# A change to a kernel

A Trainium2 kernel in raw Bass. Each change is traced through the code before it is run; then its result is given, and at the end why.

## The inputs

From the reference program:

~~~python
D_MODEL = 1024
BATCH = 1
SEQ = 512
DEPTH = 1
CHUNK = 64
N_MEM = 256
EPS = 1e-6
A_HEADS = 16
A_KV_HEADS = 2
A_HEAD_DIM = 64
A_GROUP = A_HEADS // A_KV_HEADS
WINDOW = 128
WIN_CHUNKS = WINDOW // CHUNK
KEY_SPAN = WIN_CHUNKS * CHUNK
REL_BUCKETS = 32
REL_MAX_DIST = WINDOW
X_HEADS = 4
X_HEAD_DIM = 128
POOL_WINDOWS = (2, 4, 8, 16)
POOL_GROUPS = len(POOL_WINDOWS)
POOL_GROUP_DIM = 128
POOL_WIDTH = POOL_GROUPS * POOL_GROUP_DIM
N_BRANCH = 3
D_FF = -(-8 * D_MODEL // 768) * 256
A_Q = A_HEADS * A_HEAD_DIM
A_KV = A_KV_HEADS * A_HEAD_DIM
X_Q = X_HEADS * X_HEAD_DIM
IN_COLS = A_Q + 2 * A_KV + X_Q + POOL_WIDTH + N_BRANCH * D_MODEL
kernel_name = "hybrid_swa_sink_pool_memxattn_block"
_drawn_inputs = setup_inputs
def setup_inputs(seed: int = 0) -> dict:
    key = jax.random.key(seed)
    ks = jax.random.split(key, 24)
    f32 = jnp.float32
    def nrm(k, shape, fan_in):
        return jax.random.normal(k, shape, f32) * (fan_in ** -0.5)
    def gain(k, shape):
        return jnp.ones(shape, f32) + 0.02 * jax.random.normal(k, shape, f32)
    L = DEPTH
    return {
        "x": jax.random.normal(ks[0], (BATCH, SEQ, D_MODEL), f32),
        "mem": jax.random.normal(ks[1], (BATCH, N_MEM, D_MODEL), f32),
        "norm_mix_pre": gain(ks[2], (L, D_MODEL)),
        "norm_mix_post": gain(ks[3], (L, D_MODEL)),
        "norm_mem": gain(ks[4], (L, D_MODEL)),
        "w_in": nrm(ks[5], (L, D_MODEL, IN_COLS), D_MODEL),
        "rel_bias": 0.1 * jax.random.normal(ks[6], (REL_BUCKETS, A_HEADS), f32),
        "attn_sinks": 0.5 * jax.random.normal(ks[7], (L, A_HEADS), f32),
        "w_mem_kv": nrm(ks[8], (L, D_MODEL, 2 * X_Q), D_MODEL),
        "w_pool_map": nrm(ks[9], (L, POOL_GROUPS, POOL_GROUP_DIM, POOL_GROUP_DIM), POOL_GROUP_DIM),
        "pool_scale": gain(ks[10], (L, POOL_WIDTH)),
        "w_branch_a": nrm(ks[11], (L, A_Q, D_MODEL), A_Q),
        "w_branch_x": nrm(ks[12], (L, X_Q, D_MODEL), X_Q),
        "w_branch_p": nrm(ks[13], (L, POOL_WIDTH, D_MODEL), POOL_WIDTH),
        "w_out": nrm(ks[14], (L, D_MODEL, D_MODEL), D_MODEL),
        "norm_ffn_pre": gain(ks[15], (L, D_MODEL)),
        "norm_ffn_post": gain(ks[16], (L, D_MODEL)),
        "w_ffn_gate": nrm(ks[17], (L, D_MODEL, D_FF), D_MODEL),
        "w_ffn_up": nrm(ks[18], (L, D_MODEL, D_FF), D_MODEL),
        "w_ffn_down": nrm(ks[19], (L, D_FF, D_MODEL), D_FF),
    }
def setup_inputs(seed=0):
    import zlib
    import numpy as np
    out = dict(_drawn_inputs(seed))
    spreads = {}
    factors = {'norm_mix_pre': 3.073,
     'norm_mix_post': 3.653,
     'norm_mem': 8.0,
     'rel_bias': 14.997,
     'attn_sinks': 64.0,
     'pool_scale': 9.841,
     'norm_ffn_pre': 3.447,
     'norm_ffn_post': 51.976}
    for name, (base, spread) in spreads.items():
        noise = np.random.default_rng([zlib.crc32(name.encode()), seed]).standard_normal(out[name].shape)
        drawn = base * np.exp(spread * noise) if base else spread * noise
        out[name] = __import__('jax').numpy.asarray(drawn.astype(out[name].dtype))
    for name, factor in factors.items():
        out[name] = (out[name] * factor).astype(out[name].dtype)
    return out
~~~

## The kernel

This version passes the check below. Parts that the changes do not touch are left out, as marked.

~~~python
import math
from contextlib import ExitStack
import numpy as np
import concourse.bass as bass
from concourse import mybir
F32 = mybir.dt.float32
F32R = mybir.dt.float32r
BF16 = mybir.dt.bfloat16
ALU = mybir.AluOpType
ACT = mybir.ActivationFunctionType
AX_X = mybir.AxisListType.X
P = 128
SEQ, D, N_MEM = 512, 1024, 256
TT, MT, KT = SEQ // P, N_MEM // P, D // P
CHUNK = 64
NC_ = SEQ // CHUNK
A_HEADS, HD, GROUPS = 16, 64, 2
KEYS = 2 * CHUNK
X_HEADS = 4
# ... lines 20 to 24 left out
A_SCALE = float(HD) ** -0.5
X_SCALE = float(P) ** -0.5
REL_BUCKETS = 32
K_COL = A_HEADS * HD
V_COL = K_COL + P
# ... lines 30 to 37 stand in the diff
DOWN_ORDER = (0, 3, 2, 1)
PAIRS = FT // 2 - 1
OPS = 7
SPLIT_ORDER = (0, 1, 3, 2, 4, 5, 6)
# ... lines 42 to 44 left out
def bucket_ranges():
    rel = np.arange(-(KEYS - 1), CHUNK)[::-1]
    nb, n = REL_BUCKETS // 2, np.abs(rel)
    exact = nb // 2
    large = exact + (np.log(np.maximum(n, 1) / exact) / np.log(KEYS / exact) * (nb - exact)).astype(np.int32)
# ... lines 50 to 55 left out
def plan():
    steps = [[("mem", h)] for h in range(2 * X_HEADS)]
    steps += [[("k", 0)], [("v", 0)]]
    steps += [[("q", j)] for j in range(8)]
    steps += [[("qx", h)] for h in range(X_HEADS)]
    steps += [[("pin", g)] for g in range(4)]
    def gates(jp):
        return [[("gate", 6 * jp + 2 * b + i)] for b in range(3) for i in range(2)]
# ... lines 64 to 73 left out
    for c, at in ((1, n - 2), (0, n - 6)):
# ... lines 75 to 79 left out
def encoder_block(nc, x, mem, g_mix_pre, g_mix_post, g_mem, w_in, rel_bias, sinks, w_mem_kv, w_pool_map,
# ... lines 81 to 84 left out
    tiles = [t for s in steps for t in s]
    tile_no = {t: n for n, t in enumerate(tiles)}
    step_end = np.cumsum([len(s) for s in steps]).tolist()
    at_stream = {g: n for n, g in enumerate(stream)}
    UNIT0 = steps.index([("q", 5)])
    copied_kinds = ("mem", "k", "v", "q", "qx", "pin", "gate")
    copied_no, merged_no = {}, {}
    for t in tiles:
        d = copied_no if t[0] in copied_kinds else merged_no
        d[t] = len(d) + 1
    def ap(t, offset, pattern):
        return bass.AP(t.tensor, t.offset + offset, pattern)
# ... lines 97 to 99 left out
    def sb(name, kb, shape, dt=F32):
        return nc.alloc_sbuf_tensor_at(name, shape, dt, offset=BASE + int(kb * KB))
    raw = [sb(f"raw{i}", 8 * i, [P, 2, 1024]) for i in range(2)]
    narrow_at = [16, 24, 32, 196]
    w_hi = [sb(f"w_hi{i}", a, [P, 8, P], F32R) for i, a in enumerate(narrow_at)]
    w_lo = [sb(f"w_lo{i}", a + 4, [P, 8, P], F32R) for i, a in enumerate(narrow_at)]
    hT_hi, hT_lo = sb("hT_hi", 40, [P, KT, SEQ], F32R), sb("hT_lo", 56, [P, KT, SEQ], F32R)
    memT_hi, memT_lo = sb("memT_hi", 72, [P, KT, N_MEM], F32R), sb("memT_lo", 80, [P, KT, N_MEM], F32R)
    gates = sb("gates", 72, [P, 12, SEQ])
    k_dup = sb("k_dup", 96, [P, GROUPS, CHUNK + SEQ])
# ... lines 110 to 117 stand in the diff
    oa_hi, oa_lo = sb("oa_hi", 128, [P, 8, SEQ], F32R), sb("oa_lo", 144, [P, 8, SEQ], F32R)
    x_in = sb("x_in", 128, [P, TT, D])
    mem_in = sb("mem_in", 144, [P, MT, D])
    square0 = sb("square0", 152, [P, D])
    g_mem_b = sb("g_mem_b", 156, [P, D])
    q = sb("q", 160, [P, 4, NC_, 2, CHUNK])
    g_mix_pre_b = sb("g_mix_pre_b", 172, [P, D])
    ox_hi, ox_lo = sb("ox_hi", 160, [P, 4, SEQ], F32R), sb("ox_lo", 168, [P, 4, SEQ], F32R)
    op_hi, op_lo = sb("op_hi", 176, [P, 4, SEQ], F32R), sb("op_lo", 184, [P, 4, SEQ], F32R)
    mvT = sb("mvT", 176, [P, X_HEADS, N_MEM])
    rel_row = sb("rel_row", 180, [A_HEADS, 192])
    bias_back = sb("bias_back", 184, [P, GROUPS, 4, KEYS])
    relT = sb("relT", 181, [A_HEADS, REL_BUCKETS])
    qx = sb("qx", 192, [P, X_HEADS, SEQ])
    mk = sb("mk", 200, [P, X_HEADS, N_MEM])
# ... lines 133 to 135 left out
    wo_hi = [sb(f"wo_hi{k}", a, [P, D], F32R) for k, a in enumerate(out_at)]
    wo_lo = [sb(f"wo_lo{k}", a + 4, [P, D], F32R) for k, a in enumerate(out_at)]
# ... lines 138 to 140 left out
    for i, b in enumerate(("B11", "B21", "B12", "B22")):
        h2[b] = [sb(f"{b}_{part}", 148 + 8 * i + 4 * m, [P, 4, 2 * P], F32R) for m, part in enumerate(("hi", "lo"))]
    for i, b in enumerate(("T1", "T2", "T3", "T4")):
        h2[b] = [sb(f"{b}_{part}", 40 + 8 * i + 4 * m, [P, 4, 2 * P], F32R) for m, part in enumerate(("hi", "lo"))]
# ... lines 145 to 147 left out
    plain = {b: sb(f"{b}_f32", 112 + 4 * i, [P, 4, 2 * P]) for i, b in enumerate(("B11", "B21", "B12", "B22"))}
    plain |= {b: sb(f"{b}_f32", 96 + 4 * i, [P, 4, 2 * P]) for i, b in enumerate(("T1", "T2", "T3", "T4"))}
    sums = [sb("sum_odd", 180, [P, 4, 2 * P]), sb("sum_even", 184, [P, 4, 2 * P])]
    op_at = [72, 76, 80, 16, 20, 24, 28]
    op_slot = [[sb(f"op{i}_{part}", a, [P, 4, 2 * P], F32R) for a, part in zip(at, ("hi", "lo"))]
               for i, at in enumerate(((72, 76), (80, 192), (16, 20), (24, 28)))]
    up_out, gate_out = sb("up_out", 32, [P, 2, SEQ]), sb("gate_out", 36, [P, 2, SEQ])
    kept = {u: sb(u, 196 + 2 * n, [P, 2, 2 * P]) for n, u in enumerate(("U1", "U2", "U3"))}
# ... lines 156 to 158 left out
    wd_hi = [sb(f"wd_hi{k}", a, [P, D], F32R) for k, a in enumerate(down_at)]
    wd_lo = [sb(f"wd_lo{k}", a + 4, [P, D], F32R) for k, a in enumerate(down_at)]
    down_f_at = [164, 168] + op_at
    NF = len(down_f_at)
    df_hi = [sb(f"df_hi{k}", a, [P, SEQ], F32R) for k, a in enumerate(down_f_at)]
    df_lo = [sb(f"df_lo{k}", a + 2, [P, SEQ], F32R) for k, a in enumerate(down_f_at)]
    w_map = sb("w_map", 204, [P, 4, P])
    square1 = sb("square1", 204, [P, D], BF16)
    ident = sb("ident", 206, [P, P])
    gain_row, ones_row = sb("gain_row", 188, [1, D]), sb("ones_row", 196, [1, P])
    small_at = [206.5]
    def small(name, shape):
        t = sb(name, small_at[0], shape)
        small_at[0] += 32 * math.ceil(4 * int(np.prod(shape[1:])) / 32) / KB
        return t
    sink = small("sink", [P, GROUPS, 4])
    scale_p = small("scale_p", [P, 4])
    inv_count = small("inv_count", [P, PAD])
    minus_half, warm = small("minus_half", [P, 1]), small("warm", [P, 1])
# ... lines 178 to 189 stand in the diff
    norm_parts = [1] * NORM_MIX + [2, 1] * TT + [2] * TT
    norm_part = [sum(norm_parts[:n]) for n in range(len(norm_parts))]
    with ExitStack() as ctx:
        pair = [ctx.enter_context(nc.psum_tensor(f"pair{i}", [P, 2, SEQ], F32)) for i in range(4)]
        def bk(i):
# ... lines 195 to 201 stand in the diff
        mem_loaded = [sem(f"mem_loaded{i}") for i in range(MT)]
        x_loaded = [sem(f"x_loaded{i}") for i in range(TT)]
        x_again = [sem(f"x_again{i}") for i in range(TT)]
# ... lines 205 to 213 left out
        tile_full, tile_copied, tile_merged = sem("tile_full"), sem("tile_copied"), sem("tile_merged")
        scores_full, scores_read, neg_max_ready, exps_done = (sem(n) for n in ("scores_full", "scores_read", "neg_max_ready", "exps_done"))
        probs_ready, probs_turned, probsT_ready = (sem(n) for n in ("probs_ready", "probs_turned", "probsT_ready"))
        o_full, o_hi_done, o_split = sem("o_full"), sem("o_hi_done"), sem("o_split")
# ... lines 218 to 266 left out
        def wait_split_free(eng, s):
            kind, n = stream[s]
            if kind == "step" and n >= 3:
                eng.wait_ge(tile_full, step_end[n - 3])
            elif kind == "out" and n < 4:
                eng.wait_ge(tile_full, tile_no[("gate", 23)] + 1)
            elif kind == "out":
                eng.wait_ge(tile_full, len(tiles))
                eng.wait_ge(mrg_split, KT)
            elif kind == "ffn" and n < 3:
                eng.wait_ge(tile_full, len(tiles))
            elif kind == "ffn" and n == 3:
                eng.wait_ge(out_full, TT)
            elif kind == "down" and n < 2:
# ... lines 281 to 284 left out
            elif kind == "down" and n < ND:
                eng.wait_ge(product_done, OPS * (PAIRS - 1) + n - 1)
            elif kind == "down":
                eng.wait_ge(down_used, n - ND + 1)
        def split_hi(eng, s):
# ... lines 290 to 292 left out
            eng.activation(split_at(s)[0], raw_view(s), ACT.Copy).then_inc(weights_hi, 1)
        def split_lo(eng, s):
            eng.wait_ge(weights_hi, s + 1)
            hi, lo = split_at(s)
            eng.tensor_tensor(lo, raw_view(s), hi.bitcast(F32), ALU.subtract).then_inc(weights_split, 1)
        def stream_upto(step):
# ... lines 299 to 314 stand in the diff
            return dst[:, 4 * h:4 * h + 4, P * t:P * t + P]
        def as4(v):
            return v.rearrange("p (j q) -> p j q", j=4)
        E_MEM, E_X = 2 * MT, 2 * MT + 2 * TT
# ... lines 319 to 332 left out
        def both(name):
            return pair["CDAB".index(name)][:, :, 0:2 * P]
        def f_pair(j):
            return f[:, bass.ds(2 * j, 2), :]
        def h2_at(t, h, hi):
            return h2[f"B{h + 1}{t // 2 + 1}"][0 if hi else 1][:, :, P * (t % 2):P * (t % 2) + P]
        block = ctx.enter_context(nc.Block())
        @block.sync
        def _(sp):
            chunks = len(stream) // 2
            def load_chunk(c):
                if c >= 2:
                    sp.wait_ge(weights_split, 2 * c - 2)
                for h, src in enumerate(chunk_halves(stream[2 * c])):
                    dst = raw[c % 2][:, h, :]
                    if len(src.shape) == 3:
                        dst = dst.rearrange("p (k n) -> p k n", k=4)
                    sp.dma_start(dst, src).then_inc(raw_in[c % 2], 16)
# ... lines 351 to 360 left out
            sp.dma_start(scale_p[:, :], pool_scale).then_inc(smalls_loaded, 16)
# ... lines 362 to 366 left out
            for i in range(4 * GROUPS):
# ... lines 368 to 371 left out
                g, pr = divmod(i, 4)
                for half in range(2):
                    head = 8 * g + 4 * (pr % 2) + pr // 2 + 2 * half
                    sp.dma_start(bias_back[64 * half:64 * half + 64, g, pr, :],
                                 ap(rel_dram, 192 * head, [[1, CHUNK], [1, KEYS]])).then_inc(bias_loaded, 16)
# ... lines 377 to 379 left out
            sp.wait_ge(tile_full, len(tiles))
# ... lines 381 to 386 left out
            def load_block(name, j):
                v, chunk = (up_v, UP) if name[1] == "1" else (gate_v, GATE)
                h = int(name[2]) - 1
                sp.dma_start(raw[chunk][:, h, :].rearrange("p (k n) -> p k n", k=4),
                             v[:, 4 * h:4 * h + 4, bass.ds(2 * P * j, 2 * P)]).then_inc(block_in[name], 16)
# ... lines 392 to 423 left out
        def _(pool):
            pool.memset(ident[:, :], 0.0).then_inc(pool_chain, 1)
# ... lines 426 to 432 left out
            pool.memset(k_dup[:, :, 0:CHUNK], 0.0).then_inc(pads_ready, 1)
            pool.memset(vT[:, 0:CHUNK], 0.0).then_inc(pads_ready, 1)
            pool.wait_ge(consts_ready, PAD + 2)
            chain = [1]
            def link(ins):
                chain[0] += 1
                ins.then_inc(pool_chain, 1)
                pool.wait_ge(pool_chain, chain[0])
# ... lines 441 to 455 left out
            for g, w in enumerate(POOL_WINDOWS):
                src = pooled[g % 2]
                pool.wait_ge(tile_copied, copied_no[("pin", g)])
                if g >= 1:
                    pool.wait_ge(tile_full, tile_no[("map", g - 1)] + 1)
# ... lines 461 to 466 left out
                link(pool.tensor_scalar(diff[:, PAD:], cur[:, PAD:], 1.0 / w, 0.0, ALU.mult, ALU.add))
                link(pool.tensor_tensor(diff[:, PAD:PAD + w - 1], cur[:, PAD:PAD + w - 1], inv_count[:, 0:w - 1], ALU.mult))
                pool.tensor_tensor(diff[:, PAD:], diff[:, PAD:], src[:, PAD:], ALU.subtract).then_inc(pool_diff_ready, 1)
# ... lines 470 to 473 left out
            for t in (1, 2):
                pool.wait_ge(turned_split, E_V + 2 * t + 2)
                for h in range(2):
                    b = f"B{h + 1}{t // 2 + 1}"
                    pool.tensor_tensor(plain[b][:, :, P * (t % 2):P * (t % 2) + P], h2_at(t, h, True).bitcast(F32),
                                       h2_at(t, h, False).bitcast(F32), ALU.add).then_inc(plain_ready, 1)
# ... lines 480 to 484 left out
        def _(act):
# ... lines 486 to 489 left out
            def mean_square(src, n, scratch, h=0):
                c = norm_part[n] + h
                act.activation(scratch, src, ACT.Square, scale=1.0 / math.sqrt(D),
                               accum_out=part_meansq[:, c:c + 1]).then_inc(squares_summed, 1)
                act.wait_ge(squares_summed, c + 1)
            def turn_hi(e):
                act.wait_ge(rows_turned, e + 1)
# ... lines 497 to 521 stand in the diff
                act.activation(o_at(u, True), o_psum(u), ACT.Copy).then_inc(o_hi_done, 1)
# ... lines 523 to 529 stand in the diff
                    act.activation(dst, src[:, 0:N_MEM], ACT.Copy).then_inc(tile_copied, 1)
                elif kind == "k":
                    act.wait_ge(pads_ready, 2)
                    for g in range(GROUPS):
                        for half in range(2):
                            ins = act.activation(k_dup[64 * half:64 * half + 64, g, CHUNK:],
                                                 src[64 * g:64 * g + 64, :], ACT.Copy)
                    ins.then_inc(tile_copied, 1)
                elif kind == "v":
                    act.activation(vT[:, CHUNK:], src, ACT.Copy).then_inc(tile_copied, 1)
                elif kind == "q":
                    act.activation(q[:, i // 2, :, i % 2, :], src.rearrange("p (c t) -> p c t", c=NC_), ACT.Copy)\
                        .then_inc(tile_copied, 1)
                elif kind == "qx":
                    act.activation(qx[:, i, :], src, ACT.Copy).then_inc(tile_copied, 1)
                elif kind == "pin":
# ... lines 546 to 548 left out
                    act.activation(pooled[i % 2][:, PAD:], src, ACT.Copy).then_inc(tile_copied, 1)
                elif kind == "gate":
                    if i >= 12:
                        act.wait_ge(mrg_split, 2 * (i // 6) - 2)
                    act.activation(gates[:, i % 12, :], src, ACT.Copy).then_inc(tile_copied, 1)
                elif kind == "map":
                    act.activation(op_hi[:, i, :], src, ACT.Copy, scale=scale_p[:, i:i + 1]).then_inc(map_hi_done, 1)
            def sigmoids(j):
                for b in range(3):
                    i = 6 * (j // 2) + 2 * b + j % 2
                    act.wait_ge(tile_copied, copied_no[("gate", i)])
                    v = gates[:, i % 12, :]
                    act.activation(v, v, ACT.Sigmoid).then_inc(sigmoid_ready, 1)
            def merged_hi(j):
                act.wait_ge(mixed_ready, j + 1)
                act.activation(mrg_hi[:, j, :], mixed[j % 2][:, :], ACT.Copy).then_inc(mrg_hi_done, 1)
# ... lines 565 to 572 left out
                    turn_hi(2 * m + h)
                split_hi(act, m)
            act.wait_ge(gain_spread, 2)
            act.activation(g_mix_pre_b[:, :], pair[1][:, :, :].rearrange("p a b -> p (a b)"), ACT.Copy)\
# ... lines 577 to 585 stand in the diff
                    turned_x(TT - 1)
# ... lines 587 to 594 stand in the diff
                            take(t)
                if s < TT:
                    act.wait_ge(x_loaded[s], 16)
# ... lines 598 to 605 stand in the diff
                merged_hi(j)
            def h2_hi(t):
                for h in range(2):
                    act.wait_ge(rows_turned, E_V + 2 * t + h + 1)
                    act.activation(h2_at(t, h, True), as4(row_bank(t, h)), ACT.Copy)\
# ... lines 611 to 626 left out
            def operand_hi(j, m):
# ... lines 628 to 632 left out
                act.activation(op_slot[m % 4][0][:, :, :], op_source(m), ACT.Copy).then_inc(ops_hi, 1)
            def t_hi(b, n):
                act.wait_ge(plain_ready, n)
                act.activation(h2[b][0][:, :, :], plain[b][:, :, :], ACT.Copy).then_inc(t_hi_done, 1)
            def plain_copy(t):
                act.wait_ge(out_full, TT)
                for h in range(2):
                    act.wait_ge(turned_split, E_V + 2 * t + h + 1)
                    act.activation(plain[f"B{h + 1}{t // 2 + 1}"][:, :, P * (t % 2):P * (t % 2) + P], as4(row_bank(t, h)),
                                   ACT.Copy).then_inc(plain_ready, 1)
            def keep(u):
                act.activation(kept[u][:, :, :], both("A"), ACT.Copy).then_inc(kept_ready, 1)
# ... lines 645 to 647 left out
            def down_f_hi(k):
# ... lines 649 to 653 left out
                act.activation(df_hi[k % NF][:, :], f[:, k, :], ACT.Copy).then_inc(f_hi_done, 1)
# ... lines 655 to 667 left out
            act.activation(gate_out[:, 0, :], bk(2), ACT.Silu).then_inc(silu_ready, 1)
            act.wait_ge(ffn_full, 4)
            act.activation(gate_out[:, 1, :], bk(3), ACT.Silu).then_inc(silu_ready, 1)
# ... lines 671 to 703 left out
            pair_of_tiles(PAIRS, last=True)
# ... lines 705 to 713 left out
        def _(dve):
            chain = [0]
            def link(ins):
                chain[0] += 1
                ins.then_inc(vec_chain, 1)
                dve.wait_ge(vec_chain, chain[0])
            def norm_rows(dst, src, n, gain):
                dve.wait_ge(rstd_ready, n + 1)
                dve.scalar_tensor_tensor(out=dst, in0=src, scalar=rstd[:, n:n + 1], in1=gain, op0=ALU.mult,
                                         op1=ALU.mult).then_inc(rows_normed, 1)
            def turn_lo(e):
                dve.wait_ge(turned_hi, e + 1)
                dve.tensor_tensor(turned_at(e, False), as4(bk(4 + e % 4)), turned_at(e, True).bitcast(F32),
                                  ALU.subtract).then_inc(turned_split, 1)
# ... lines 728 to 736 stand in the diff
                        dve.wait_ge(bias_loaded, 16 * 16)
                        v = bias_back[:, :, :, :]
# ... lines 739 to 774 stand in the diff
                dve.tensor_tensor(o_at(u, False), o_psum(u), o_at(u, True).bitcast(F32), ALU.subtract)\
# ... lines 776 to 782 stand in the diff
                kind, j = t
                n = tile_no[t]
                b = "axp".index(kind)
                gate = gates[:, (6 * (j // 2) + 2 * b + j % 2) % 12, :]
                dve.wait_ge(tile_full, n + 1)
                dve.wait_ge(sigmoid_ready, 3 * j + 3)
# ... lines 789 to 795 stand in the diff
                    if kind == "p":
                        link(ins)
                    else:
                        ins.then_inc(mixed_ready, 1)
            def merged_lo(j):
                dve.wait_ge(mrg_hi_done, j + 1)
                dve.tensor_tensor(mrg_lo[:, j, :], mixed[j % 2][:, :], mrg_hi[:, j, :].bitcast(F32), ALU.subtract)\
# ... lines 803 to 810 left out
            hi, lo = split_at(0)
            for h, signal in enumerate((half_split, weights_split)):
                if h == 1:
                    turn_lo(2)
                ks = slice(4 * h, 4 * h + 4)
                dve.tensor_tensor(lo[:, ks, :], raw_view(0)[:, ks, :], hi[:, ks, :].bitcast(F32), ALU.subtract)\
                   .then_inc(signal, 1)
            turn_lo(3)
            split_lo(dve, 1)
# ... lines 820 to 832 stand in the diff
                    split_lo(dve, done)
                    done += 1
                if s < TT:
                    norm_rows(x_in[:, s, :], x_in[:, s, :], NORM_X + s, g_mix_pre_b[:, :])
                if s >= 1:
                    for t in steps[s - 1]:
                        if t[0] == "map":
                            map_lo(t[1])
                        elif t[0] in "axp":
# ... lines 842 to 844 left out
                if s == X_AFTER[-1] + 1:
                    dve.wait_ge(rel_loaded, 16)
                    ranges = bucket_ranges()
                    for n, (a, b, bucket) in enumerate(ranges):
                        ins = dve.tensor_copy(rel_row[:, a:b], relT[:, bucket:bucket + 1].to_broadcast([A_HEADS, b - a]))
# ... lines 850 to 852 left out
                if s == 11:
                    for e in range(E_X, E_V):
                        dve.wait_ge(rows_turned, e + 1)
                        if e < E_MV:
                            dst = mv[:, e - E_X, :, :]
# ... lines 858 to 865 stand in the diff
                merged_lo(j)
            def gained(t, h, n, number, y=y):
                dve.wait_ge(squares_summed, norm_part[n] + h + 1)
                dve.tensor_tensor(y[t % 2][:, 512 * h:512 * h + 512], row_bank(t, h),
                                  g_post_b[:, 512 * h:512 * h + 512], ALU.mult).then_inc(rows_gained, 1)
                dve.wait_ge(rows_gained, number)
            def add_rows(t, n, lo, hi, y=y):
                return dve.scalar_tensor_tensor(out=x1[:, t, lo:hi], in0=y[t % 2][:, lo:hi], scalar=rstd[:, n:n + 1],
                                                in1=x1[:, t, lo:hi], op0=ALU.mult, op1=ALU.add)
            def h2_lo(t):
                for h in range(2):
                    dve.wait_ge(turned_hi, E_X + 2 * t + h + 1)
                    dve.tensor_tensor(h2_at(t, h, False), as4(row_bank(t, h)), h2_at(t, h, True).bitcast(F32),
                                      ALU.subtract).then_inc(turned_split, 1)
# ... lines 880 to 898 left out
            def operand_lo(j, m):
                hi, lo = op_slot[m % 4]
                dve.wait_ge(ops_hi, op_number(j, m))
                dve.tensor_tensor(lo[:, :, :], op_source(m), hi[:, :, :].bitcast(F32), ALU.subtract).then_inc(ops_split, 1)
# ... lines 903 to 919 left out
            def t_lo(b, number):
                hi, lo = h2[b]
                dve.wait_ge(t_hi_done, number)
                dve.tensor_tensor(lo[:, :, :], plain[b][:, :, :], hi[:, :, :].bitcast(F32), ALU.subtract).then_inc(t_split, 1)
            def first_f(i):
                dve.wait_ge(silu_ready, i + 1)
                dve.tensor_tensor(f[:, i, :], gate_out[:, i, :], bk(i), ALU.mult).then_inc(f_ready, 1)
# ... lines 927 to 929 left out
            def f_out(j):
                dve.wait_ge(silu_done, j)
                dve.tensor_tensor(f_pair(j), up_out[:, :, :], gate_out[:, :, :], ALU.mult).then_inc(f_ready, 2)
# ... lines 933 to 1009 left out
        def _(pe):
            def three(dst, whi, wlo, xhi, xlo, first, last, swap=False, onto=False):
# ... lines 1012 to 1014 left out
                for n, (a, b) in enumerate(pairs):
                    ins = pe.matmul(dst, a, b, start=first and n == 0, stop=last and n == 2,
                                    skip_group_check=onto)
                return ins
            def turn_to(dst, src):
                for i in range(4):
                    ins = pe.transpose(dst[:, P * i:P * i + P], src[:, P * i:P * i + P], ident[:, :])
                ins.then_inc(rows_turned, 1)
            def turn_rows(src, e):
                pe.wait_ge(rows_normed, e // 2 + 1)
                if E_MEM <= e:
                    pe.wait_ge(turned_split, e - 3)
                turn_to(bk(4 + e % 4), src)
# ... lines 1028 to 1036 stand in the diff
                        pe.wait_ge(tile_merged, merged_no[before])
                if kind == "map":
                    pe.wait_ge(pool_diff_ready, i + 1)
                    pe.matmul(dst, w_map[:, i, :], diff_at(i)[:, PAD:], start=True, stop=True).then_inc(tile_full, 1)
# ... lines 1041 to 1046 left out
                else:
                    pe.wait_ge(weights_split, at_stream[("step", s)] + 1)
                if kind == "mem":
                    xhi, xlo, dst = memT_hi, memT_lo, dst[:, 0:N_MEM]
                elif kind in ("a", "p", "x"):
                    xhi, xlo = {"a": (oa_hi, oa_lo), "p": (op_hi, op_lo), "x": (ox_hi, ox_lo)}[kind]
# ... lines 1053 to 1058 left out
                if kind == "a":
                    pe.wait_ge(o_split, A_UNITS)
                if kind == "p":
                    pe.wait_ge(tile_merged, merged_no[("map", 3)])
                if kind == "x":
                    pe.wait_ge(o_split, UNITS)
                ks = {"p": range(4), "x": range(4, 8)}.get(kind, range(8))
                for k in ks:
                    kx = k - 4 if kind == "x" else k
                    if s == 0 and k == 4:
                        pe.wait_ge(weights_split, 1)
# ... lines 1070 to 1076 stand in the diff
                kind, a, b = unit_of(u)
                if u >= 1:
                    pe.wait_ge(scores_read if u <= A_UNITS else exps_done, u)
                else:
                    pe.wait_ge(turned_split, E_V)
                if kind == "a":
# ... lines 1083 to 1117 stand in the diff
                for _ in range(n):
                    pe.transpose(bk(bank)[:, 0:P], ident[:, :], ident[:, :])
            pe.wait_ge(consts_ready, PAD + 2)
# ... lines 1121 to 1125 left out
            pe.wait_ge(gain_loaded["pre"], 16)
            for h in range(2):
                pe.matmul(bk(2 + h), ones_row[:, :], gain_row[:, 512 * h:512 * h + 512], start=True, stop=True)\
# ... lines 1129 to 1143 stand in the diff
                        turn_rows(x_in[:, t, 512 * h:512 * h + 512], E_MEM + 2 * t + h)
                if s == 10:
                    pe.wait_ge(tile_copied, copied_no[("v", 0)])
                    for m in range(MT):
                        e = E_X + m
                        pe.wait_ge(turned_split, e - 3)
                        for h in range(X_HEADS):
                            ins = pe.transpose(bk(4 + e % 4)[:, P * h:P * h + P], mvT[:, h, P * m:P * m + P], ident[:, :])
                        ins.then_inc(rows_turned, 1)
                    for half in range(2):
                        e = E_MV + half
                        pe.wait_ge(turned_split, e - 3)
                        for i in range(4):
                            c = 4 * half + i
                            ins = pe.transpose(bk(4 + e % 4)[:, P * i:P * i + P], vT[:, CHUNK * c:CHUNK * c + P], ident[:, :])
# ... lines 1159 to 1163 left out
            for t in range(TT):
                if t == 1:
                    pe.wait_ge(tile_merged, merged_no[tiles[-1]])
# ... lines 1167 to 1254 left out
def kernel(**inputs):
# ... lines 1256 to 1259 left out
    for name in _INS:
# ... lines 1261 to 1271 left out
        args.append(nc.dram_tensor(f"in_{name}", a.shape, mybir.dt.from_np(a.dtype), kind="ExternalInput").ap())
# ... lines 1273 to 1276 left out
~~~

## The check

Each version is built for the chip and then run in the instruction-level simulator with its race detector on. The run must end, and the outputs must be finite and agree with the reference within bounds. A version can fail by a data race, a semaphore race, a deadlock, NaN or inf, wrong values, a read of memory that it has not written, or a refusal by the build. The simulator fills memory that was never written with NaN and refuses most reads of bytes that still belong to an earlier tile.

## Change 1, to the kernel above

~~~diff
--- before.py
+++ after.py
@@ -30,8 +30,8 @@
 QX_COL = V_COL + P
 PIN_COL = QX_COL + X_HEADS * P
 GATE_COL = PIN_COL + 4 * P
-A_UNITS = GROUPS * NC_
-X_UNITS = X_HEADS * 2
+A_UNITS = GROUPS * NC_ // 2
+X_UNITS = X_HEADS
 UNITS = A_UNITS + X_UNITS
 KB = 1024
 PAIR_OF = (2, 0, 1, 3)
@@ -110,8 +110,7 @@
     v_c = sb("v_c", 100.5, [P, NC_, P])
     bias = sb("bias", 104.5, [P, GROUPS, 4, KEYS])
     mv = sb("mv", 108.5, [P, MT, X_HEADS, P])
-    probs = [sb(f"probs{i}", 112.5 + 2 * i, [P, 4, P]) for i in range(2)]
-    probsT = sb("probsT", 116.5, [P, 4, P])
+    probs = sb("probs", 112.5, [P, 8, P])
     pooled = [sb(f"pooled{i}", 118.5 + 2.0625 * i, [P, PAD + SEQ]) for i in range(4)]
     vT = sb("vT", 118.5, [P, CHUNK + SEQ])
     mrg_hi, mrg_lo = sb("mrg_hi", 96, [P, KT, SEQ], F32R), sb("mrg_lo", 112, [P, KT, SEQ], F32R)
@@ -178,12 +177,12 @@
     part_meansq = small("part_meansq", [P, 26])
     meansq = small("meansq", [P, 20])
     rstd = small("rstd", [P, 20])
-    row_max = [small(f"row_max{i}", [P, 4]) for i in range(2)]
-    neg_max = [small(f"neg_max{i}", [P, 4]) for i in range(2)]
-    sink_gap = [small(f"sink_gap{i}", [P, 4]) for i in range(2)]
-    row_sum = [small(f"row_sum{i}", [P, 4]) for i in range(2)]
-    denom = [small(f"denom{i}", [P, 4]) for i in range(2)]
-    inv_denom = [small(f"inv_denom{i}", [P, 4]) for i in range(2)]
+    row_max = small("row_max", [P, 8])
+    neg_max = small("neg_max", [P, 8])
+    sink_gap = small("sink_gap", [P, 8])
+    row_sum = small("row_sum", [P, 8])
+    denom = small("denom", [P, 8])
+    inv_denom = small("inv_denom", [P, 8])
     assert small_at[0] <= 207.8
     rel_dram = nc.dram_tensor("rel_scratch", [A_HEADS, 192], F32, kind="Internal").ap()
     NORM_MEM, NORM_X, NORM_MIX, NORM_POST = 0, MT, MT + TT, MT + 3 * TT
@@ -195,7 +194,18 @@
             return pair[i // 2][:, i % 2, :]
         def row_bank(t, h):
             return bk(2 * PAIR_OF[t] + h)
-        scores = pair[2]
+        scores, turned = pair[2], pair[3]
+        O_BANK = 3
+        bank_of, bank_before = [], {}
+        for n, t in enumerate(tiles):
+            step = next(i for i, end in enumerate(step_end) if n < end)
+            free = 3 if UNIT0 - 2 <= step <= UNIT0 + 2 * UNITS + 1 else 4
+            last = {b: m for m, b in enumerate(bank_of)}
+            b = min(range(free), key=lambda i: last.get(i, -1))
+            bank_of.append(b)
+            bank_before[n] = last.get(b)
+        last_in_o_bank = max(n for n, b in enumerate(bank_of) if b == O_BANK and n < step_end[UNIT0])
+        first_in_o_bank = min(n for n, b in enumerate(bank_of) if b == O_BANK and n >= step_end[UNIT0])
         def sem(name):
             return ctx.enter_context(nc.semaphore(name))
         raw_in = [sem(f"raw_in{i}") for i in range(2)]
@@ -299,16 +309,21 @@
             return at_stream[("step", min(step + 2, NS - 1))] + 1
         def unit_of(u):
             if u < A_UNITS:
-                return "a", u // NC_, u % NC_
-            return "x", (u - A_UNITS) // 2, (u - A_UNITS) % 2
+                return "a", u // (NC_ // 2), u % (NC_ // 2)
+            return "x", u - A_UNITS, 0
+        def unit_at(step, phase):
+            u, r = divmod(step - UNIT0, 2)
+            return u if r == phase and 0 <= u < UNITS else None
         def o_at(u, hi):
             kind, a, b = unit_of(u)
             if kind == "a":
-                return (oa_hi if hi else oa_lo)[:, 4 * a:4 * a + 4, CHUNK * b:CHUNK * b + CHUNK]
-            return (ox_hi if hi else ox_lo)[:, a, 2 * P * b:2 * P * b + 2 * P]
+                at = 2 * CHUNK * b
+                v = (oa_hi if hi else oa_lo)[:, 4 * a:4 * a + 4, at:at + 2 * CHUNK]
+                return v.rearrange("p j (c t) -> p c j t", c=2)
+            return (ox_hi if hi else ox_lo)[:, a, :]
         def o_psum(u):
-            v = bk(7)[:, 0:2 * P]
-            return v.rearrange("p (j q) -> p j q", j=4) if u < A_UNITS else v
+            v = bk(O_BANK)
+            return v.rearrange("p (c j t) -> p c j t", c=2, j=4) if u < A_UNITS else v
         def turned_at(e, hi):
             t, h = (e // 2, e % 2) if e < 2 * MT else (e // 2 - MT, e % 2)
             dst = ((memT_hi, memT_lo) if e < 2 * MT else (hT_hi, hT_lo))[0 if hi else 1]
@@ -497,25 +512,22 @@
                 act.activation(turned_at(e, True), as4(bk(4 + e % 4)), ACT.Copy).then_inc(turned_hi, 1)
             def probsT_copy(u):
                 act.wait_ge(probs_turned, u + 1)
-                if u >= 1:
-                    act.wait_ge(o_full, u)
-                act.activation(probsT[:, :, :], as4(bk(6)), ACT.Copy).then_inc(probsT_ready, 1)
+                act.activation(probs[:, :, :], turned[:, :, :].rearrange("p a (b k) -> p (a b) k", b=4), ACT.Copy)\
+                   .then_inc(probsT_ready, 1)
             def exps(u):
                 kind, a, b = unit_of(u)
                 act.wait_ge(neg_max_ready, u + 1)
-                pr = probs[u % 2]
                 if kind == "a":
+                    for i in range(8):
+                        act.activation(probs[:, i, :], probs[:, i, :], ACT.Exp, bias=neg_max[:, i:i + 1],
+                                       accum_out=row_sum[:, i:i + 1])
+                    act.activation(sink_gap[:, :], sink_gap[:, :], ACT.Exp).then_inc(exps_done, 1)
+                else:
+                    flat = probs[:, :, :].rearrange("p (t m) k -> p t (m k)", t=4)
                     for i in range(4):
-                        act.activation(pr[:, i, :], pr[:, i, :], ACT.Exp, bias=neg_max[u % 2][:, i:i + 1],
-                                       accum_out=row_sum[u % 2][:, i:i + 1])
-                    act.activation(sink_gap[u % 2][:, :], sink_gap[u % 2][:, :], ACT.Exp).then_inc(exps_done, 1)
-                else:
-                    act.wait_ge(probs_turned, u - 1)
-                    flat = pr[:, :, :].rearrange("p (t m) k -> p t (m k)", t=2)
-                    for i in range(2):
-                        ins = act.activation(flat[:, i, :], scores[:, i, 0:N_MEM], ACT.Exp,
-                                             bias=neg_max[u % 2][:, i:i + 1], scale=X_SCALE,
-                                             accum_out=row_sum[u % 2][:, i:i + 1])
+                        at = N_MEM * (i % 2)
+                        ins = act.activation(flat[:, i, :], scores[:, i // 2, at:at + N_MEM], ACT.Exp,
+                                             bias=neg_max[:, i:i + 1], scale=X_SCALE, accum_out=row_sum[:, i:i + 1])
                     ins.then_inc(exps_done, 1)
             def o_hi(u):
                 act.wait_ge(o_full, u + 1)
@@ -523,7 +535,7 @@
             def take(t):
                 kind, i = t
                 n = tile_no[t]
-                src = bk(n % 4)
+                src = bk(bank_of[n])
                 act.wait_ge(tile_full, n + 1)
                 if kind == "mem":
                     dst = mk[:, i, :] if i < X_HEADS else mvT[:, i - X_HEADS, :]
@@ -577,9 +589,8 @@
                .then_inc(gain_copied, 1)
             done = 2
             for s in range(NS):
-                u = s - UNIT0
-                if 0 <= u - 2 < UNITS:
-                    o_hi(u - 2)
+                if unit_at(s - 2, 0) is not None:
+                    o_hi(unit_at(s - 2, 0))
                 if s >= 2 and steps[s - 2][0][0] == "p":
                     merged_hi(steps[s - 2][0][1])
                 if s - 1 == X_AFTER[-1]:
@@ -587,8 +598,6 @@
                 while done < stream_upto(s):
                     split_hi(act, done)
                     done += 1
-                if 0 <= u - 1 < UNITS:
-                    probsT_copy(u - 1)
                 if s >= 1:
                     for t in steps[s - 1]:
                         if t in copied_no or t[0] == "map":
@@ -598,8 +607,10 @@
                     mean_square(x_in[:, s, :], NORM_X + s, square0[:, :])
                 if s - 1 in X_AFTER[:-1]:
                     turned_x(X_AFTER.index(s - 1))
-                if 0 <= u < UNITS:
-                    exps(u)
+                if unit_at(s, 1) is not None:
+                    probsT_copy(unit_at(s, 1))
+                if unit_at(s, 0) is not None:
+                    exps(unit_at(s, 0))
                 if steps[s][0][0] == "a":
                     sigmoids(steps[s][0][1])
             for j in (KT - 2, KT - 1):
@@ -728,9 +739,12 @@
             def turned_x(t):
                 for h in range(2):
                     turn_lo(E_MEM + 2 * t + h)
+            def heads(v):
+                return v[:, :].rearrange("p (c a) -> p c a", c=2)
+            def over_chunks(v, offset, n):
+                return bass.AP(v.tensor, v.offset + offset, [list(v.ap[0]), [0, 2], [1, n]])
             def maxima(u):
                 kind, a, b = unit_of(u)
-                pr, mx = probs[u % 2], row_max[u % 2]
                 dve.wait_ge(scores_full, u + 1)
                 if kind == "a":
                     if u == 0:
@@ -739,36 +753,34 @@
                         back = bass.AP(v.tensor, v.offset + KEYS - 1, [list(v.ap[0]), [KEYS, 4 * GROUPS], [-1, KEYS]])
                         link(dve.tensor_copy(bias[:, :, :, :].rearrange("p g a k -> p (g a) k"), back))
                         dve.wait_ge(smalls_loaded, 16 * 4)
-                    if u >= 2:
-                        dve.wait_ge(probs_turned, u - 1)
-                    dve.scalar_tensor_tensor(out=pr[:, :, :].rearrange("p (a b) k -> p a b k", a=2),
-                                             in0=scores[:, :, 0:2 * KEYS].rearrange("p a (b k) -> p a b k", b=2),
-                                             scalar=A_SCALE,
-                                             in1=bias[:, a, :, :].rearrange("p (a b) k -> p a b k", a=2),
+                    dve.scalar_tensor_tensor(out=probs[:, :, :].rearrange("p (c a) k -> p c (a k)", c=2),
+                                             in0=scores[:, :, :], scalar=A_SCALE,
+                                             in1=over_chunks(bias[:, :, :, :], 4 * KEYS * a, 4 * KEYS),
                                              op0=ALU.mult, op1=ALU.add).then_inc(scores_read, 1)
                     dve.wait_ge(scores_read, u + 1)
                     if b == 0:
-                        link(dve.memset(pr[:, :, 0:CHUNK], -1e30))
-                    link(dve.tensor_reduce(mx[:, :], pr[:, :, :], AX_X, ALU.max))
-                    link(dve.tensor_tensor(mx[:, :], mx[:, :], sink[:, a, :], ALU.max))
-                    dve.tensor_tensor(sink_gap[u % 2][:, :], sink[:, a, :], mx[:, :], ALU.subtract)
-                    dve.tensor_scalar(neg_max[u % 2][:, :], mx[:, :], -1.0, None, ALU.mult).then_inc(neg_max_ready, 1)
-                else:
-                    link(dve.tensor_reduce(mx[:, 0:2], scores[:, :, 0:N_MEM], AX_X, ALU.max))
-                    dve.tensor_scalar(neg_max[u % 2][:, 0:2], mx[:, 0:2], -X_SCALE, None, ALU.mult)\
+                        link(dve.memset(probs[:, 0:4, 0:CHUNK], -1e30))
+                    sinks_of = over_chunks(sink[:, :, :], 4 * a, 4)
+                    link(dve.tensor_reduce(row_max[:, :], probs[:, :, :], AX_X, ALU.max))
+                    link(dve.tensor_tensor(heads(row_max), heads(row_max), sinks_of, ALU.max))
+                    dve.tensor_tensor(heads(sink_gap), sinks_of, heads(row_max), ALU.subtract)
+                    dve.tensor_scalar(neg_max[:, :], row_max[:, :], -1.0, None, ALU.mult).then_inc(neg_max_ready, 1)
+                else:
+                    link(dve.tensor_reduce(row_max[:, 0:4].rearrange("p (a b) -> p a b", a=2),
+                                           scores[:, :, :].rearrange("p a (b k) -> p a b k", b=2), AX_X, ALU.max))
+                    dve.tensor_scalar(neg_max[:, 0:4], row_max[:, 0:4], -X_SCALE, None, ALU.mult)\
                        .then_inc(neg_max_ready, 1)
             def normalise(u):
                 kind, a, b = unit_of(u)
-                pr, r = probs[u % 2], inv_denom[u % 2]
                 dve.wait_ge(exps_done, u + 1)
                 if kind == "a":
-                    link(dve.tensor_tensor(denom[u % 2][:, :], row_sum[u % 2][:, :], sink_gap[u % 2][:, :], ALU.add))
-                    link(dve.reciprocal(r[:, :], denom[u % 2][:, :]))
-                    v, n, w = pr[:, :, :], 4, KEYS
-                else:
-                    link(dve.reciprocal(r[:, 0:2], row_sum[u % 2][:, 0:2]))
-                    v, n, w = pr[:, :, :].rearrange("p (t m) k -> p t (m k)", t=2), 2, N_MEM
-                dve.tensor_tensor(v, v, r[:, 0:n].unsqueeze(2).to_broadcast([P, n, w]), ALU.mult)\
+                    link(dve.tensor_tensor(denom[:, :], row_sum[:, :], sink_gap[:, :], ALU.add))
+                    link(dve.reciprocal(inv_denom[:, :], denom[:, :]))
+                    v, n, w = probs[:, :, :], 8, KEYS
+                else:
+                    link(dve.reciprocal(inv_denom[:, 0:4], row_sum[:, 0:4]))
+                    v, n, w = probs[:, :, :].rearrange("p (t m) k -> p t (m k)", t=4), 4, N_MEM
+                dve.tensor_tensor(v, v, inv_denom[:, 0:n].unsqueeze(2).to_broadcast([P, n, w]), ALU.mult)\
                    .then_inc(probs_ready, 1)
             def o_lo(u):
                 dve.wait_ge(o_hi_done, u + 1)
@@ -776,7 +788,7 @@
                    .then_inc(o_split, 1)
             def map_lo(g):
                 dve.wait_ge(map_hi_done, g + 1)
-                dve.scalar_tensor_tensor(out=op_lo[:, g, :], in0=bk(tile_no[("map", g)] % 4), scalar=scale_p[:, g:g + 1],
+                dve.scalar_tensor_tensor(out=op_lo[:, g, :], in0=bk(bank_of[tile_no[("map", g)]]), scalar=scale_p[:, g:g + 1],
                                          in1=op_hi[:, g, :].bitcast(F32), op0=ALU.mult, op1=ALU.subtract)\
                    .then_inc(tile_merged, 1)
             def merge(t):
@@ -789,7 +801,7 @@
                 if kind == "p" and j >= 1:
                     dve.wait_ge(mixed_ready, j)
                 dst = mixed[j % 2] if kind == "a" else part
-                dve.tensor_tensor(dst[:, :], bk(n % 4), gate, ALU.mult).then_inc(tile_merged, 1)
+                dve.tensor_tensor(dst[:, :], bk(bank_of[n]), gate, ALU.mult).then_inc(tile_merged, 1)
                 dve.wait_ge(tile_merged, merged_no[t])
                 if kind != "a":
                     ins = dve.tensor_tensor(mixed[j % 2][:, :], mixed[j % 2][:, :], part[:, :], ALU.add)
@@ -820,13 +832,14 @@
             dve.wait_ge(gain_copied, 1)
             done = 2
             for s in range(NS):
-                u = s - UNIT0
-                if 0 <= u - 2 < UNITS:
-                    o_lo(u - 2)
+                if unit_at(s - 2, 0) is not None:
+                    o_lo(unit_at(s - 2, 0))
                 if s >= 2 and steps[s - 2][0][0] == "p":
                     merged_lo(steps[s - 2][0][1])
-                if 0 <= u < UNITS:
-                    maxima(u)
+                if unit_at(s, 0) is not None:
+                    maxima(unit_at(s, 0))
+                if unit_at(s, 1) is not None:
+                    normalise(unit_at(s, 1))
                 if s - 1 == X_AFTER[-1]:
                     turned_x(TT - 1)
                 while done < stream_upto(s):
@@ -858,8 +871,6 @@
                         else:
                             dst = v_c[:, 4 * (e - E_MV):4 * (e - E_MV) + 4, :]
                         dve.tensor_copy(dst, as4(bk(4 + e % 4))).then_inc(turned_split, 1)
-                if 0 <= u < UNITS:
-                    normalise(u)
             for t in steps[NS - 1]:
                 merge(t)
             for j in (KT - 2, KT - 1):
@@ -1028,9 +1039,11 @@
             def tile(t, s, midway=None):
                 kind, i = t
                 n = tile_no[t]
-                dst = bk(n % 4)
-                if n >= 4:
-                    before = tiles[n - 4]
+                dst = bk(bank_of[n])
+                if n == first_in_o_bank:
+                    pe.wait_ge(o_split, UNITS)
+                elif bank_before[n] is not None:
+                    before = tiles[bank_before[n]]
                     if before in copied_no:
                         pe.wait_ge(tile_copied, copied_no[before])
                     else:
@@ -1070,7 +1083,7 @@
                         pe.wait_ge(turned_split, E_MEM)
                     ins = three(dst, whi[:, k, :], wlo[:, k, :], xhi[:, kx, :], xlo[:, kx, :],
                                 k == ks[0], k == ks[-1])
-                    if midway and k == ks[len(ks) // 2 - 1]:
+                    if midway and k == ks[5 * len(ks) // 8 - 1]:
                         midway()
                 ins.then_inc(tile_full, 1)
             def unit_scores(u):
@@ -1083,35 +1096,43 @@
                     pe.wait_ge(tile_copied, copied_no[("q", 4 * a + 3)])
                     for pr in range(4):
                         lo = 64 * (pr // 2)
-                        ins = pe.matmul(scores[:, pr // 2, KEYS * (pr % 2):KEYS * (pr % 2) + KEYS],
-                                        q[lo:lo + 64, 2 * a + pr % 2, b, :, :].rearrange("p j t -> p (j t)"),
-                                        k_dup[lo:lo + 64, a, CHUNK * b:CHUNK * b + KEYS], start=True, stop=True)
+                        for c in range(2):
+                            ch = 2 * b + c
+                            ins = pe.matmul(scores[:, c, KEYS * pr:KEYS * pr + KEYS],
+                                            q[lo:lo + 64, 2 * a + pr % 2, ch, :, :].rearrange("p j t -> p (j t)"),
+                                            k_dup[lo:lo + 64, a, CHUNK * ch:CHUNK * ch + KEYS], start=True, stop=True)
                 else:
                     pe.wait_ge(tile_copied, copied_no[("qx", a)])
-                    for i in range(2):
-                        at = P * (2 * b + i)
-                        ins = pe.matmul(scores[:, i, 0:N_MEM], qx[:, a, at:at + P], mk[:, a, :], start=True, stop=True)
+                    for i in range(4):
+                        at = N_MEM * (i % 2)
+                        ins = pe.matmul(scores[:, i // 2, at:at + N_MEM], qx[:, a, P * i:P * i + P], mk[:, a, :],
+                                        start=True, stop=True)
                 ins.then_inc(scores_full, 1)
             def unit_turn(u):
                 pe.wait_ge(probs_ready, u + 1)
                 if u >= 1:
                     pe.wait_ge(probsT_ready, u)
-                for i in range(4):
-                    dst = i if u < A_UNITS else 2 * (i % 2) + i // 2
-                    ins = pe.transpose(bk(6)[:, P * dst:P * dst + P], probs[u % 2][:, i, :], ident[:, :])
+                for i in range(8):
+                    at = i if u < A_UNITS else 4 * (i % 2) + i // 2
+                    ins = pe.transpose(turned[:, at // 4, P * (at % 4):P * (at % 4) + P], probs[:, i, :], ident[:, :])
                 ins.then_inc(probs_turned, 1)
             def unit_out(u):
                 kind, a, b = unit_of(u)
                 pe.wait_ge(probsT_ready, u + 1)
                 if u >= 1:
                     pe.wait_ge(o_split, u)
+                else:
+                    pe.wait_ge(tile_copied, copied_no[tiles[last_in_o_bank]])
                 if kind == "a":
-                    for half in range(2):
-                        ins = pe.matmul(bk(7)[64 * half:64 * half + 64, 0:2 * P], v_c[:, b, 64 * a:64 * a + 64],
-                                        probsT[:, 2 * half:2 * half + 2, :], start=True, stop=True)
+                    for c in range(2):
+                        for half in range(2):
+                            i = 4 * c + 2 * half
+                            ins = pe.matmul(bk(O_BANK)[64 * half:64 * half + 64, 2 * P * c:2 * P * c + 2 * P],
+                                            v_c[:, 2 * b + c, 64 * a:64 * a + 64], probs[:, i:i + 2, :],
+                                            start=True, stop=True)
                 else:
                     for m in range(MT):
-                        ins = pe.matmul(bk(7)[:, 0:2 * P], mv[:, m, a, :], probsT[:, 2 * m:2 * m + 2, :],
+                        ins = pe.matmul(bk(O_BANK), mv[:, m, a, :], probs[:, 4 * m:4 * m + 4, :],
                                         start=(m == 0), stop=(m == MT - 1))
                 ins.then_inc(o_full, 1)
             def warm_up(n, bank):
@@ -1129,15 +1150,14 @@
                   .then_inc(gain_spread, 1)
                 warm_up(WARM_UP[MT], 1)
             for s in range(NS):
-                u = s - UNIT0
-                if 0 <= u < UNITS:
-                    unit_scores(u)
-                midway = (lambda: unit_turn(u - 1)) if 0 <= u - 1 < UNITS else None
+                if unit_at(s - 2, 0) is not None:
+                    unit_out(unit_at(s - 2, 0))
+                if unit_at(s, 0) is not None:
+                    unit_scores(unit_at(s, 0))
+                midway = (lambda: unit_turn(unit_at(s, 1))) if unit_at(s, 1) is not None else None
                 for t in steps[s]:
                     tile(t, s, midway)
                     midway = None
-                if 0 <= u - 1 < UNITS:
-                    unit_out(u - 1)
                 if s in X_AFTER:
                     t = X_AFTER.index(s)
                     for h in range(2):
~~~

### Trace

1. Hunks in order.
 - `A_UNITS` goes 16 to 8, `X_UNITS` 8 to 4, `UNITS` 24 to 12.
 - `probs` becomes one [P,8,P] buffer at 112.5 and `probsT` goes.
 - The six statistics become single [P,8] tiles.
 - `turned = pair[3]`, `O_BANK = 3`, and tiles take banks from `bank_of`.
 - `unit_of`, `unit_at`, `o_at` and `o_psum` are remapped.
 - ACT: `probsT_copy` writes back into `probs`; `exps` runs 8 or 4 rows; `take` uses `bank_of`.
 - ACT loop: units run every second step.
 - DVE: `maxima`, `normalise`, `map_lo` and `merge` are remapped, and `normalise` moves earlier.
 - PE: bank waits, midway point, scores, turn and out change; `unit_out` moves to the start of step s.

2. Bank assignment. Steps 0 to 7 are mem, 8 k, 9 v, 10 to 17 q, so `UNIT0` = 15. Tiles 0 to 12 take 0,1,2,3,...,0. Steps 13 to 40 have `free = 3`. Tile 13 sees last uses 12, 9, 10 in banks 0, 1, 2 and takes bank 1 with `bank_before` 9; tile 14 takes 2 and tile 15 takes 0. The last use of bank 3 before the units is tile 11, of kind q. `unit_out(0)` waits `copied_no[tiles[last_in_o_bank]]`, which is that tile. The first tile at step 41 finds bank 3 least recent and waits `o_split` 12. Bank 3 is handed over both ways.

3. Schedule. Unit u has scores at step 15+2u, turn at 16+2u, out at 17+2u. Unit 0 needs q3 (step 13); unit 4 at step 23 needs q7 (step 17); unit 8 at step 31 needs qx 0 (step 18). Unit 11 is at 37, 38, 39. The former last unit was scored at step 38 and split on DVE at step 40; now `o_lo(11)` is at 39. The last a unit is split at step 31 instead of 32. The waits of a and x tiles on `o_split` are met no later than before.

4. Deadlock? At step 16 PE stops midway for `probs_ready` 1. DVE gives it in iteration 16 after `exps_done` 1, from the end of ACT iteration 15. That needs `neg_max_ready` 1, which needs the scores at the start of PE step 15. At 17 `unit_out(0)` needs `probsT_ready` 1, given in ACT iteration 16 after the midway turn. ACT's `take` of step 15 precedes `probsT_copy(0)`, so a tile of step 16 reusing a bank is not blocked. Steps 27/28 (unit 6) and 37/38/39 repeat this. The makeup of multi-tile steps is partly left out, and no printed line closes a cycle.

5. Is `probs` overwritten while in use? `probsT_copy` waits `probs_turned` u+1, after all eight transposes. Unit u+1's DVE write waits `scores_full` u+2, and PE issues `unit_out(u)` before those scores; the Trainium skill's "TensorE: Matmul & The Clock Gate" says matmuls complete in program order. For x units ACT writes only after `neg_max_ready`, behind the same chain. `mrg_lo` overlaps from 112, but its first write follows x tiles that waited `o_split` 12. These bytes are safe.

6. Statistics in one copy: `maxima(u+1)` comes after `normalise(u)`, which waited `exps_done` u+1, so ACT is finished with `neg_max`, and `denom` was linked. ACT writes `row_sum` again only after the next `neg_max_ready`. No race here.

7. Index agreement. For a, `probs` row is 4c+pr, the bias is repeated with [0,2] over 4*KEYS elements, and the memset masks rows 0:4, chunk 0. Out reads rows 4c+2half and the next, giving columns 256c+128(pr%2)+64j+t, which match `o_psum` and `o_at`. For x, row i=2t+m goes to 4m+t and out takes 4m:4m+4, 512 columns, one bank. `row_max[:, 0:4]` reshaped 2x2 gives index i. The values agree.

8. Shared zero regions: each a-unit matmul is a whole group with `start=True, stop=True`, so clearing written bits loses nothing. The x groups run m=0 then m=1 undisturbed. The output halves at partitions 0 and 64 are column tiles, allowed in one bank.

9. Reading of scores by engines: `unit_scores(u)` waits `scores_read` u up to u=8 and `exps_done` u from 9. There are exactly 8 increments of `scores_read`, so u=8 passes. DVE's reduce finishes before ACT's exps. Bank 3 goes ACT (`o_hi_done`), DVE, then `o_split` to PE. Engine against engine is guarded.

10. Is PE against itself guarded in the scores? Here `lo = 64 * (pr // 2)` gives operands at partitions 0:64 for pr 0 and 1, and 64:128 for pr 2 and 3: K=64 in row tile 0 and row tile 64. The removed destination was `scores[:, pr // 2, ...]`, so row tile 0 wrote only bank 4 and row tile 64 only bank 5. The new destination is `scores[:, c, KEYS * pr:...]`. By hand:
 - pr0: rows 0, banks 4, 5.
 - pr1: rows 0, banks 4, 5.
 - pr2: rows 64, banks 4, 5.
 - pr3: rows 64, banks 4, 5.

 All write 128 partitions, so every quadrant is shared.

11. Does something separate them? There is no wait inside the pr loop. PSUM — Partial Sum Buffer, in the Trainium skill, says two TensorE writes from different row tiles of one tiling mode into one bank and quadrant collide, and that software must synchronise them; disjoint columns do not help. Queue order covers start and end order, not overlap between row tiles. The inner c loop puts one other-bank matmul between the two bank-4 writers (pr1,c0) and (pr2,c0), likewise for bank 5. That spaces them but is no semaphore. This pattern occurs in all eight a units, first at step 15.

12. Remaining places. `5*len(ks)//8-1` gives index 4 of 8 and 1 of 4, both present. The DVE subtract in `o_lo` now has three free dimensions; the passing `scalar_tensor_tensor` used as many on that engine. [P,8] tiles take 32 bytes each, so the small area shrinks.

13. Weighing: dependencies, addresses and arithmetic hold. The one unguarded place is step 10, where two row tiles write the same score banks with nothing ordering them, a separation the earlier version had. The forecast is a PSUM bank conflict in unit 0's scores; the doubt is whether the intervening matmul spaces them enough or the detector accepts queue order.

Verdict before the run: it fails with a data race (chance of passing: 45 in 100).

### Result

The version failed with a data race.

~~~text
PsumBankConflict: PSUM bank conflict (core 0): PE WRITE(pair2) and the earlier PE WRITE(pair2) both use PSUM bank 4, partitions 0-31, and nothing orders them: the earlier instruction is PE instruction #465 and engine PE is only synchronized with PE instructions through #438. PSUM collision: two Tensor Engine matmuls from different row tiles (stationary operands at SBUF partitions 0 and 64, tiling mode 64x128) write the same PSUM bank quadrant (partitions 0-127 and 0-127) without ordering. The PE array runs different row tiles of one tiling mode concurrently; on trn2 this is NRT error 1004 (PSUM_COLLISION) at 4 or more fp32 columns per matmul and silently wrong sums at 1-2 columns.
Prior Instruction I-3073 :  PE Matmult out=[dt.float32@pair2_set+128:[[1024, 128], [1, 128]]] in=[dt.float32@k_dup_64_set:[[1152, 64], [1, 128]], dt.float32@q_82_set+1024:[[4096, 64], [1, 128]]] start_tensor_calc=True stop_tensor_calc=True tile_size=(64, 128) tile_position=(0, 0) 
Current Instruction I-3075 :  PE Matmult out=[dt.float32@pair2_set+256:[[1024, 128], [1, 128]]] in=[dt.float32@k_dup_64_set+73728:[[1152, 64], [1, 128]], dt.float32@q_82_set+262144:[[4096, 64], [1, 128]]] start_tensor_calc=True stop_tensor_calc=True tile_size=(64, 128) tile_position=(64, 0) 
~~~

## Trying a fix

Step 10 of the trace found this: instruction I-3073 is pr 1, chunk 0 at `tile_position=(0, 0)`, and I-3075 is pr 2, chunk 0 at (64, 0). Both write bank 4. A repair can give each row tile its own bank, with `maxima` reading the same layout.

~~~diff
--- before.py
+++ after.py
@@ -754,7 +754,8 @@
                         link(dve.tensor_copy(bias[:, :, :, :].rearrange("p g a k -> p (g a) k"), back))
                         dve.wait_ge(smalls_loaded, 16 * 4)
-                    dve.scalar_tensor_tensor(out=probs[:, :, :].rearrange("p (c a) k -> p c (a k)", c=2),
-                                             in0=scores[:, :, :], scalar=A_SCALE,
-                                             in1=over_chunks(bias[:, :, :, :], 4 * KEYS * a, 4 * KEYS),
+                    dve.scalar_tensor_tensor(out=probs[:, :, :].rearrange("p (c h l) k -> p c h (l k)", c=2, h=2),
+                                             in0=scores[:, :, :].rearrange("p h (c m) -> p c h m", c=2), scalar=A_SCALE,
+                                             in1=over_chunks(bias[:, :, :, :], 4 * KEYS * a, 4 * KEYS)
+                                             .rearrange("p c (h m) -> p c h m", h=2),
                                              op0=ALU.mult, op1=ALU.add).then_inc(scores_read, 1)
                     dve.wait_ge(scores_read, u + 1)
@@ -1099,5 +1100,6 @@
                         for c in range(2):
                             ch = 2 * b + c
-                            ins = pe.matmul(scores[:, c, KEYS * pr:KEYS * pr + KEYS],
+                            at = 2 * KEYS * c + KEYS * (pr % 2)
+                            ins = pe.matmul(scores[:, pr // 2, at:at + KEYS],
                                             q[lo:lo + 64, 2 * a + pr % 2, ch, :, :].rearrange("p j t -> p (j t)"),
                                             k_dup[lo:lo + 64, a, CHUNK * ch:CHUNK * ch + KEYS], start=True, stop=True)
~~~

Row tile 0 now writes only bank 4 and row tile 64 only bank 5. Each bank holds two chunks of 256 columns, 512 in all. The DVE view swaps bank and chunk back, so `probs` row 4c+pr and every later reader stay unchanged. The new risks are three free dimensions with a zero step in the bias, which the build may refuse, and a later fault that this early stop hid. Both look small, since the printed waits hold. Chance of passing: 84 in 100.

The patched version was refused by the build.

~~~text
AssertionError: scalar_tensor_tensor: in0 lowers to [[1024, 128], [256, 2], [512, 2], [1, 256]], which has 3 free dimensions of more than one element; the compiler back end takes at most two besides the partition dimension (contiguous dimensions merge: slice or rearrange the operand so that they do, or issue one scalar_tensor_tensor per outer index) (the compiler back end: "ScalarTensorTensor instruction requires 2D or 3D inputs")
  line 1296, in kernel: encoder_block(nc, *args, result)
  line 724, in encoder_block: @block.vector
  line 841, in _: maxima(unit_at(s, 0))
  line 756, in maxima: dve.scalar_tensor_tensor(out=probs[:, :, :].rearrange("p (c h l) k -> p c h (l k)", c=2, h=2),
~~~

### A second try, on top of the first

The run shows that the cause in the first try stands but its patch fell short: the build stopped before any simulation. With h as bank and c as chunk, `in0` walks c by 256, h by 512 and m by 1 within partition step 1024. The destination order c, h, m puts the smaller step 256 outside 512, so no two of the dimensions merge. That leaves three free dimensions where the message allows `scalar_tensor_tensor` at most two. A repair can keep the bank layout and split the read. With one instruction per chunk, `in0` is [512, 2], [1, 256], while the output is four consecutive rows of `probs` and the bias four consecutive rows, so no zero step is needed there. `scores_read` must still rise once per unit, on the second instruction, because `unit_scores` and `maxima` count units by it.

~~~diff
--- before.py
+++ after.py
@@ -754,9 +754,11 @@
                         link(dve.tensor_copy(bias[:, :, :, :].rearrange("p g a k -> p (g a) k"), back))
                         dve.wait_ge(smalls_loaded, 16 * 4)
-                    dve.scalar_tensor_tensor(out=probs[:, :, :].rearrange("p (c h l) k -> p c h (l k)", c=2, h=2),
-                                             in0=scores[:, :, :].rearrange("p h (c m) -> p c h m", c=2), scalar=A_SCALE,
-                                             in1=over_chunks(bias[:, :, :, :], 4 * KEYS * a, 4 * KEYS)
-                                             .rearrange("p c (h m) -> p c h m", h=2),
-                                             op0=ALU.mult, op1=ALU.add).then_inc(scores_read, 1)
+                    for c in range(2):
+                        at = 2 * KEYS * c
+                        ins = dve.scalar_tensor_tensor(out=probs[:, 4 * c:4 * c + 4, :].rearrange("p (h l) k -> p h (l k)", h=2),
+                                                       in0=scores[:, :, at:at + 2 * KEYS], scalar=A_SCALE,
+                                                       in1=bias[:, a, :, :].rearrange("p (h l) k -> p h (l k)", h=2),
+                                                       op0=ALU.mult, op1=ALU.add)
+                    ins.then_inc(scores_read, 1)
                     dve.wait_ge(scores_read, u + 1)
                     if b == 0:
~~~

Every operand now has at most two free dimensions, and the shapes agree at 2 by 256. The first instruction carries no increment, but the second runs behind it on the same engine, as with `sink_gap` before `neg_max`, so `scores_read` covers both. Eight increments still come from the a units. The bank separation is now simulated for the first time; a later race that the early stop hid remains the main risk, and no printed wait suggests one. Chance of passing: 88 in 100.

The patched version passed the check.

The patched version passed with each row tile in its own score bank. This pass bears the cause out; the build refusal before it could not, since nothing was simulated then. The first try called the risk of a refusal small because the printed waits hold, but waits say nothing about the shapes that the build takes, and the operand it refused was `in0`, which has no zero step. The patched version was not run on a chip. The patch cures the fault and keeps the two-chunk units, the single `probs` buffer and the schedule. It gives up the single read of the scores: each a unit now takes two `scalar_tensor_tensor` instructions. One increment of `scores_read`, on the second, was enough for the check. The printed code shows no other place to mend.

## Why change 1 failed

The deciding rule stands in the Trainium skill's "PSUM — Partial Sum Buffer" and in the first message: different row tiles of one tiling mode may not write one bank and quadrant unordered, and disjoint columns do not help. Before the change, `scores[:, pr // 2, ...]` gave each row tile its own bank.

A chip is exposed too. The page measures error 1004 at 4 or more fp32 columns, and these matmuls have 128. This kernel's exact spacing on a chip is not run.

The trace in hindsight. The forecast was right, by the right cause, and steps 10 and 11 decided it. The result settles the doubt in step 13: for the checker, neither queue order nor one intervening matmul orders different row tiles of one tiling mode. The comparison in step 12 does not hold: the operands of the earlier `scalar_tensor_tensor` merge to at most two free dimensions, the limit that the build later named. The `tensor_tensor` in `o_lo` passed all the same. The patched version keeps the bank schedule, single `probs` buffer and unit timing, so its pass supports steps 2 to 7 there. Steps 3 and 4 rested in part on the left-out body of `plan`, and step 4 said so.

To carry over. When a change remaps the PSUM destinations of matmuls whose operands start at different partitions, list row tile against bank for each one. Two row tiles of one tiling mode meeting in one bank and quadrant need an ordering beyond the queue, even on disjoint columns.
